# A change to a kernel

A Trainium2 kernel in raw Bass. Each change is traced through the code before it is run; then its result is given, and at the end why.

## The inputs

From the reference program:

~~~python
D_MODEL = 1024
BATCH = 1
SEQ = 1024
DEPTH = 1
DEC_BATCH = 8
DEC_SEQ = 4
PAST_LEN = 8192
PAGE_SIZE = 128
N_META = 16
N_BRANCH = 4
N_HEADS = 4
BRANCH_W = D_MODEL // N_BRANCH
HEAD_V = BRANCH_W // N_HEADS
HGRN_DK = HEAD_V
RWKV_N = HEAD_V
GLA_DK = HEAD_V // 2
MLSTM_DK = HEAD_V // 2
RWKV_W_LORA = D_MODEL // 16
RWKV_A_LORA = D_MODEL // 16
RWKV_G_LORA = D_MODEL // 8
RWKV_LN_EPS = 64e-5
GLA_GATE_RANK = 16
GLA_GATE_TAU = 16.0
CONV_W = 4
D_FF = 4 * D_MODEL
CHUNK = 64
EPS = 1e-6
HG_SIZES = (N_HEADS * HGRN_DK, N_HEADS * HGRN_DK, BRANCH_W, BRANCH_W)
RW_SIZES = (BRANCH_W, BRANCH_W, BRANCH_W, RWKV_W_LORA, RWKV_A_LORA, RWKV_G_LORA)
GL_SIZES = (N_HEADS * GLA_DK, N_HEADS * GLA_DK, BRANCH_W, GLA_GATE_RANK, BRANCH_W)
ML_SIZES = (2 * N_HEADS * MLSTM_DK, BRANCH_W, N_HEADS, N_HEADS, BRANCH_W)
RW_W = sum(RW_SIZES)
IN_SIZES = (sum(HG_SIZES), RW_W, sum(GL_SIZES), sum(ML_SIZES), N_BRANCH * D_MODEL)
IN_COLS = sum(IN_SIZES)
~~~

The reference program's inputs, by name, type and shape:

~~~text
x_prompt: float32 [1, 1024, 1024]
x_sample: float32 [8, 4, 1024]
state_hgrn: float32 [1, 8, 4, 64, 64]
state_rwkv: float32 [1, 8, 4, 64, 64]
state_rwkv_shift: float32 [1, 8, 1024]
state_gla: float32 [1, 8, 4, 32, 64]
state_mlstm_c: float32 [1, 8, 4, 32, 64]
state_mlstm_n: float32 [1, 8, 4, 32]
state_mlstm_m: float32 [1, 8, 4]
state_mlstm_conv: float32 [1, 8, 3, 256]
meta_tokens: float32 [16, 1024]
norm_mix: float32 [1, 1024]
norm_mlp: float32 [1, 1024]
norm_final: float32 [1024]
w_in: float32 [1, 1024, 7704]
hgrn_lb: float32 [1, 256]
hgrn_norm: float32 [1, 256]
rwkv_mu: float32 [1, 1024]
rwkv_w0: float32 [1, 256]
rwkv_w_up: float32 [1, 64, 256]
rwkv_a0: float32 [1, 256]
rwkv_a_up: float32 [1, 64, 256]
rwkv_g_up: float32 [1, 128, 256]
rwkv_k_k: float32 [1, 256]
rwkv_k_a: float32 [1, 256]
rwkv_r_k: float32 [1, 256]
rwkv_ln_w: float32 [1, 256]
rwkv_ln_b: float32 [1, 256]
gla_gate_up: float32 [1, 16, 128]
gla_gate_b: float32 [1, 128]
gla_norm: float32 [1, 256]
mlstm_conv_w: float32 [1, 4, 256]
mlstm_conv_b: float32 [1, 256]
mlstm_i_b: float32 [1, 4]
mlstm_f_b: float32 [1, 4]
mlstm_norm: float32 [1, 256]
w_branch: float32 [1, 4, 256, 1024]
w_out: float32 [1, 1024, 1024]
w_up: float32 [1, 1024, 4096]
w_down: float32 [1, 4096, 1024]
~~~

## The kernel

This version passes the check below. Parts that the changes do not touch are left out, as marked.

~~~python
import numpy as np
import concourse.bass as bass
from concourse import mybir
from contextlib import ExitStack
F32 = mybir.dt.float32
U8 = mybir.dt.uint8
ALU = mybir.AluOpType
ACT = mybir.ActivationFunctionType
AX = mybir.AxisListType
D, META, SEQ, NSEQ, DSEQ, FF = 1024, 16, 1024, 8, 4, 4096
P = 128
NP = META + SEQ
NT = NP + NSEQ * DSEQ
GRP = 358
W = 3 * GRP
TILES = NT // P
LASTW = NT - TILES * P
TAIL = NP - TILES * P
SEGS = 1 + NSEQ
KD = D // P
EPS, LN_EPS = 1e-6, 64e-5
DECAY = float(np.exp(-0.5))
HALVES = [1, 2, 4, 8, 16, 32, 64]
LHALVES = [1, 2, 4, 8]
BIG = 1e30
DEPTH = 1
O_HG, O_RW, O_GL, O_ML, O_GATE = 0, 1024, 2048, 2832, 3608
ML_T = [O_ML, O_ML + 128, O_ML + 520, O_ML + 648]
ML_V = [O_ML + 256, O_ML + 384]
GL_T = [O_HG, O_HG + 128, O_HG + 256, O_HG + 384, O_HG + 768, O_HG + 896,
        O_GL, O_GL + 128, O_GL + 528, O_GL + 656]
GL_V = [O_HG + 512, O_HG + 640, O_GL + 256, O_GL + 384]
RW_T = [O_RW + 128 * j for j in range(8)]
# ... lines 34 to 41 left out
def constants():
    s, t = np.arange(P)[:, None], np.arange(P)[None, :]
    seg = np.where(np.arange(P) < TAIL, 0, 1 + (np.arange(P) - TAIL) // DSEQ)
    same = seg[:, None] == seg[None, :]
    def pair(h):
        return ((s // (2 * h)) == (t // (2 * h))) & (s % (2 * h) < h) & (t % (2 * h) >= h)
    lv = [pair(h) for h in HALVES]
    ll = [pair(h) & same for h in LHALVES]
    f = {
        "eps": np.tile(np.array([[EPS, LN_EPS]]), (P, 1)),
# ... lines 52 to 65 stand in the diff
        "bd4_l": np.kron(np.eye(P, 4), np.ones((1, LASTW))),
    }
    u = {"lv": np.stack(lv + [s == t], 1), "lvt": np.stack([m.T for m in lv], 1),
         "ll": np.stack(ll + [s == t], 1)[:, :, :LASTW], "llt": np.stack([m.T for m in ll], 1)[:, :, :LASTW]}
    f = {k: v.reshape(P, -1).astype(np.float32) for k, v in f.items()}
    u = {k: v.reshape(P, -1).astype(np.float32) for k, v in u.items()}
    return f, u
SEMAPHORES = """
# ... lines 74 to 83 stand in the diff
""".split()
GL_ATT = [0, 2, 4, 1, 3, 6, 5, 7]
class Steps:
    def __init__(self, eng, sem):
        self.eng, self.sem, self.n, self.i = eng, sem, 0, None
    def did(self, ins):
        ins.then_inc(self.sem, 1)
        self.n += 1
    def settle(self):
        if self.i is None:
            self.eng.wait_ge(self.sem, self.n)
        else:
            self.eng.wait_ge(self.sem, self.i * self.per + self.n)
    def enter(self, i, per):
        self.i, self.per, self.start = i, per, self.n
    def leave(self, times):
        assert self.n - self.start == self.per, (self.n - self.start, self.per)
        self.n, self.i = self.start + self.per * times, None
def build(nc, A, OUT, fcols, ucols, fdim, udim):
    ctx = ExitStack()
    with ctx:
        def sb(name, cols, dt=F32):
            return ctx.enter_context(nc.sbuf_tensor(name, [P, cols], dt))
        sems = {name: ctx.enter_context(nc.semaphore(name)) for name in SEMAPHORES}
        def S(name):
            return sems[name]
        HT = sb("HT", KD * W)[:, :].rearrange("p (k t) -> p k t", k=KD)
        OT = sb("OT", 8 * W)[:, :].rearrange("p (k t) -> p k t", k=8)
        CF = sb("CF", fdim)
# ... lines 113 to 115 left out
        RING = sb("RING", 2 * 8 * P)[:, :].rearrange("p (u k c) -> p u k c", u=2, k=8)
        PSt = ctx.enter_context(nc.psum_tensor("PS", [P, 8 * 512], F32))
        def PS(b, lo=0, hi=512):
            return PSt[:, b * 512 + lo:b * 512 + hi]
# ... lines 120 to 124 left out
        def mask8(name, k, rows=P):
            o, n = ucols[name]
            w = {"lv": P, "lvt": P, "ll": LASTW, "llt": LASTW}[name]
            return CU[0:rows, o + k * w:o + (k + 1) * w]
# ... lines 129 to 134 stand in the diff
            def take(self, pattern=None, rows=P, **dims):
                n = 1
                for v in dims.values():
                    n *= v
                o = self.at
                self.at += n
                assert self.at <= NA, (self.at, NA)
                x = AR[0:rows, o:o + n]
                if len(dims) > 1:
                    names = " ".join(dims)
                    x = x.rearrange(f"p ({names}) -> p {names}", **dims)
                return x
        EPS_COL = {EPS: slice(0, 1), LN_EPS: slice(1, 2)}
        ident, ones, keep = const("ident"), const("ones"), const("keep")
        bd2 = const("bd_gl")[:, 0:P]
        def cols3(b):
            return PSt[:, b * 512:(b + 3) * 512].rearrange("p (g c) -> p g c", g=3)[:, :, 0:GRP]
        def row3(x):
            return x.rearrange("p (g c) -> p g c", g=3)
        def bc(x, shape):
            return x.to_broadcast(shape)
# ... lines 156 to 179 left out
        MATT = a.take(h=4, t=P)
# ... lines 181 to 199 left out
        GATT = a.take(h=8, t=P)
        GKH = a.take(c=3 * P)
        b = Arena(0)
        GSQ = b.take(h=8, c=64)
        GON = b.take(h=8, c=64)
        GTMP = a.take(c=512)
        GMS = a.take(k=2, h=8)
        SG = a.take(s=SEGS, c=512)
# ... lines 208 to 224 left out
        RA = a.take(g=2, t=W)
        RWL = a.take(g=2, t=W)
# ... lines 227 to 231 left out
        REC = a.take(g=2, t=TILES)
# ... lines 233 to 247 left out
        RPB = b.take(h=4, k=2, t=P)
        RPK = b.take(h=4, k=2, t=P)
        RTT = b.take(h=4, t=P)
        RTI = b.take(h=4, t=P)
        RM10 = b.at
        RM1 = b.take(h=4, t=P)
        RKB = b.take(c=512)
        RV = b.take(c=256)
        RRS = b.take(c=256)
        RUS = b.take(c=256)
        RY = b.take(h=4, c=64)
        RMS_ = b.take(k=4, h=4)
        RTM = Arena(b.at).take(c=256)
# ... lines 261 to 265 left out
        assert b.at <= RTMP0 + 12 * W, b.at - RTMP0 - 12 * W
# ... lines 267 to 274 stand in the diff
        HN = HT
        HN2 = OT
# ... lines 277 to 292 left out
        def pe_pair(e, p, ev):
            for u in range(2):
# ... lines 295 to 300 stand in the diff
                e.wait_ge(S(f"banks_free{u}"), ev + 1)
                for t in range(TILES + 1):
                    w = P if t < TILES else LASTW
# ... lines 304 to 307 left out
                last.then_inc(S(f"chunk_done{u}"), 1)
# ... lines 309 to 334 left out
        def rms_act(e, st, r, rst, src, ready=None):
            for k in range(KD):
# ... lines 337 to 340 left out
                e.activation(rms_sq[r][:, k % 2, :], src[:, k, :], ACT.Square,
                             scale=D ** -0.5).then_inc(S("sq_ready"), 1)
            e.wait_ge(S("sq_used"), (r + 1) * KD)
            rstd(e, st, row3(rst), cols3(0)).then_inc(S("rstd"), 1)
        def rstd(e, st, out, in_, eps=EPS):
# ... lines 346 to 348 left out
        def rms_dve(e, r, rst, src, dst, name, each=None):
            e.wait_ge(S("rstd"), r + 1)
            for k in range(KD):
                ins = e.scalar_tensor_tensor(dst[:, k, :], src[:, k, :], col(name, k), rst, ALU.mult, ALU.mult)
                if each is not None:
# ... lines 354 to 361 stand in the diff
            e.dma_start(CF[:, :], A["cf"]).then_inc(S("consts"), 16)
            e.dma_start(CUF, A["cu"]).then_inc(S("consts"), 16)
            e.dma_start(CC[:, :], A["cols"]).then_inc(S("consts"), 16)
            for k in range(KD):
                e.dma_start(XT[:, k, :], xs[k]).then_inc(S(f"x{k}"), 16)
            e.dma_start(WS, A["w_small"]).then_inc(S("ws"), 16)
# ... lines 368 to 380 left out
        def pool_program(e):
# ... lines 382 to 436 left out
            def rw_states(out):
                for h in range(4):
# ... lines 439 to 442 left out
                    else:
                        e.dma_start(RSTATE[r, 1:, c:c + 64], A["rw"][:, h].rearrange("s k v -> k s v")).then_inc(S("rw_in"), 16)
# ... lines 445 to 447 left out
            e.wait_ge(S("rw_final"), 1)
            rw_states(True)
            e.wait_ge(S("out"), 27 * 16)
# ... lines 451 to 464 stand in the diff
            e.wait_ge(S("spilled"), 16 * KD)
            barrier(e, 5)
            barrier(e, 6)
            for k in range(KD):
                if k >= 2:
                    e.wait_ge(S("res_used"), k - 1)
                e.dma_start(XJ[:, k % 2], A["x2"][k]).then_inc(S(f"xj{k % 2}"), 16)
        @block.gpsimd
        def _(e):
# ... lines 474 to 476 left out
        def _(e):
# ... lines 478 to 502 left out
            def ml_tile(n, w, last_tile):
# ... lines 504 to 514 left out
                att = MATT.rearrange("p h t -> p (h t)")
# ... lines 516 to 557 left out
            last.then_inc(S("gl_z"), 1)
            e.wait_ge(S("banks_free0"), 10 + 1)
            e.matmul(PS(0, 0, GRP), WGA[0:16, :], GA[0:16, 2 * GRP:W], start=True, stop=True).then_inc(S("gl_z"), 1)
            e.wait_ge(S("gl_go"), 1)
            def gl_tile(n, w, last_tile):
                x, q = (GXL, GEL) if last_tile else (GX, GE)
# ... lines 564 to 599 stand in the diff
                if last_tile:
# ... lines 601 to 609 left out
                    for s in range(SEGS):
                        b = [0, 1, 2, 3, 4][s // 2]
                        last = e.matmul(PS(b, (s % 2) * 256, (s % 2) * 256 + 256), GKH[0:w, 2 * P:3 * P],
                                        GVX[0:w, s, :], start=True, stop=True)
                    last.then_inc(S("gl_ds"), 1)
# ... lines 615 to 633 stand in the diff
            e.wait_ge(S("banks_free1"), 14 + 1)
            c = 0
            for kind in range(3):
                for g in range(2):
                    if c >= 2:
                        e.wait_ge(S("rw_lev"), c - 1)
# ... lines 640 to 646 left out
            for kind in range(2):
                for g in range(2):
                    e.wait_ge(S("rw_lev"), c - 1)
                    e.wait_ge(S("rw_hs"), 2 * kind + g + 1)
# ... lines 651 to 654 left out
                    c += 1
# ... lines 656 to 661 stand in the diff
                    rhs = RC[r, g:g + 3:2, 0:w]
# ... lines 663 to 666 left out
                tt, ti, m1 = (x.rearrange("p h t -> p (h t)") for x in (RTT, RTI, RM1))
                pb = RPB.rearrange("p h k t -> p (h k t)")
                pk = RPK.rearrange("p h k t -> p (h k t)")
                e.wait_ge(S("rw_t"), n * 14 + 2)
# ... lines 671 to 685 stand in the diff
                            e.transpose(PS(2, j * P, j * P + P)[0:w], RC[:, 4 + j, 0:w], ident)
# ... lines 687 to 698 stand in the diff
                            last = e.matmul(PS(5, h * 64, h * 64 + 64)[0:w], tt[0:w, h * w:h * w + w], RRS[0:w, h * 64:h * 64 + 64],
                                            start=True, stop=True)
                        last.then_inc(S("rw_u"), 1)
                    for h in range(4):
                        o = (2 * h + k) * w
                        e.matmul(PS(bank, h * 64, h * 64 + 64)[0:w], pk[0:w, o:o + w], RV[0:w, h * 64:h * 64 + 64],
                                 start=h == 0, stop=False, skip_group_check=True)
                    if k == 1:
# ... lines 707 to 713 stand in the diff
                        for s in range(ns):
# ... lines 715 to 719 left out
                if last_tile:
                    e.wait_ge(S("rw_vx"), 1)
                    for g in range(2):
# ... lines 723 to 728 left out
                        last.then_inc(S("rw_ds"), 1)
                        if g == 0:
# ... lines 731 to 738 stand in the diff
                for g in range(2):
# ... lines 740 to 746 left out
            with e.Fori(0, 4) as jj:
# ... lines 748 to 769 stand in the diff
                for u in range(2):
                    e.wait_ge(S(f"chunk_loaded{u}"), (i + P_OUT + 1) * 16)
# ... lines 772 to 776 left out
                    last.then_inc(S(f"chunk_done{u}"), 1)
# ... lines 778 to 812 left out
        def _(e):
            st = Steps(e, S("act_step"))
            e.dma_start(WGA[0:16, :], A["w_ga"]).then_inc(S("wga"), 16)
            rms_act(e, st, 0, RST, XT, lambda k: e.wait_ge(S(f"x{k}"), 16))
            e.wait_ge(S("small"), 1)
            e.activation(row3(GA[0:16, :]), cols3(3)[0:16], ACT.Copy)
            st.did(e.activation(row3(GA[32:36, :]), cols3(3)[32:36], ACT.Copy))
# ... lines 820 to 825 stand in the diff
            def pre_conv(g):
                def emit(b):
                    lo = 2 * GRP
# ... lines 829 to 905 left out
            e.wait_ge(S("gl_zz"), 1)
# ... lines 907 to 911 left out
            def gl_tile(n, w, last_tile):
# ... lines 913 to 924 stand in the diff
            st.leave(TILES)
            gl_tile(TILES, LASTW, True)
            barrier(e, 3)
            with e.Fori(0, 4) as i:
                e.wait_ge(S("chunk_done0"), i + P_RW + 1)
                e.activation(row3(R10[:, bass.ds(i * 2, 1), :].rearrange("p o t -> p (o t)")), cols3(0),
                             ACT.Copy).then_inc(S("banks_free0"), 1)
# ... lines 932 to 934 left out
            for c in range(6):
                e.wait_ge(S("rw_lor"), c + 1)
                g, src = c % 2, cols3(3 * (c % 2))
                dst = (RWL, RA)[c // 2][:, g] if c < 4 else OT[:, 2 + g]
# ... lines 939 to 955 left out
            e.wait_ge(S("rw_ex_used"), 2)
            e.activation(RE, RX, ACT.Exp, scale=-DECAY).then_inc(S("rw_ex"), 1)
            e.wait_ge(S("rw_go"), 1)
            def rw_tile(n, w, last_tile):
                src = R10[:, :, TILES * P:NT] if last_tile else R10[:, :, bass.ds(n * P, P)]
                e.wait_ge(S("rw_pre"), n + 1)
                e.activation(RC[:, :, 0:w], src, ACT.Copy).then_inc(S("rw_copied"), 1)
                nlev = len(LHALVES) if last_tile else len(HALVES)
# ... lines 964 to 974 stand in the diff
                e.activation(RUS[0:w], PS(5, 0, 256)[0:w], ACT.Copy).then_inc(S("rw_us"), 1)
                e.wait_ge(S("rw_yc"), n + 1)
                e.activation(RSQ[0:w], RY[0:w], ACT.Square, scale=0.125).then_inc(S("rw_sq"), 1)
                e.wait_ge(S("rw_ms"), n + 1)
                rstd(e, st, RMS_[0:w, 3], RMS_[0:w, 2], LN_EPS).then_inc(S("rw_rs"), 1)
            with e.Fori(0, TILES) as n:
                st.enter(n, 1)
                rw_tile(n, P, False)
# ... lines 983 to 993 stand in the diff
                with e.Fori(0, n) as i:
                    for u in range(2):
                        e.wait_ge(S(f"chunk_done{u}"), i + (P_UP + lo + 1))
                        dst = base[:, bass.ds(i * 2 + u, 1), :].rearrange("p o t -> p (o t)")
                        e.activation(row3(dst), cols3(3 * u), ACT.Relu).then_inc(S(f"banks_free{u}"), 1)
# ... lines 999 to 1002 left out
        def _(e):
            st = Steps(e, S("dve_step"))
            e.wait_ge(S("consts"), 48)
            e.tensor_copy(CU[:, :], CUF)
# ... lines 1007 to 1014 stand in the diff
            e.wait_ge(S("ml_if"), 1)
# ... lines 1016 to 1078 left out
            def ml_tile(n, w, last_tile):
# ... lines 1080 to 1082 left out
                neg = const("neg_l" if last_tile else "neg", w)
# ... lines 1084 to 1104 left out
                e.tensor_tensor(att, pq[0], x, ALU.mult).then_inc(S("ml_att"), 1)
# ... lines 1106 to 1120 left out
                e.tensor_tensor(m[5], m[4], m[2], ALU.mult).then_inc(S("ml_ms"), 1)
# ... lines 1122 to 1178 left out
            def gl_tile(n, w, last_tile):
                x, q = (GXL, GEL) if last_tile else (GX, GE)
                nl = 5 if last_tile else 8
# ... lines 1182 to 1213 left out
                e.tensor_tensor(xk, xk, bc(kt.unsqueeze(2), [P, 3, nl + 1, w]), ALU.mult).then_inc(S("gl_qk"), 1)
                att = GATT.rearrange("p h t -> p (h t)")[0:w, 0:8 * w].rearrange("p (h t) -> p h t", h=8)
                if last_tile:
                    st.did(e.memset(att, 0.0))
                    st.settle()
                for l in range(1, nl + 1):
# ... lines 1220 to 1237 stand in the diff
                        ins = e.scalar_tensor_tensor(SG[:, 0, lo:hi], SG[:, 0, lo:hi], x[:, g, 0, P - 1:P], GTMP[:, lo:hi], ALU.mult, ALU.add)
                    st.did(ins)
# ... lines 1240 to 1246 stand in the diff
                        lo, hi = (g * P, g * P + P) if g < 2 else (256, 512)
                        if g:
# ... lines 1249 to 1264 left out
                        if g < 2:
                            st.did(ins)
                            st.settle()
                            e.sem_inc(S("gl_dsu"), 1)
                            e.sem_inc(S("gl_vx"), 1)
                        else:
                            ins.then_inc(S("gl_final"), 1)
                e.wait_ge(S("gl_ot"), n + 1)
                for j in range(4):
# ... lines 1274 to 1280 stand in the diff
                gl_tile(n, P, False)
            st.leave(TILES)
            gl_tile(TILES, LASTW, True)
            barrier(e, 3)
# ... lines 1285 to 1292 stand in the diff
            e.tensor_copy(SHO[:, :, 0:1], z[:, :, NP - 1:NP])
# ... lines 1294 to 1345 left out
            e.tensor_tensor(R10[:, 2:4], z[:, 0:2], RE, ALU.mult).then_inc(S("rw_ex_used"), 1)
# ... lines 1347 to 1350 left out
            e.tensor_tensor(R10[:, 6:8], RA, RE, ALU.mult).then_inc(S("rw_ex_used"), 1)
# ... lines 1352 to 1356 left out
            e.sem_inc(S("rw_go"), 1)
            e.wait_ge(S("rw_lev"), 10)
            e.wait_ge(S("rw_ex"), 3)
            def rw_tile(n, w, last_tile):
# ... lines 1361 to 1365 left out
                ti, tt = v4(flat[0]), v4(flat[1])
                idw = ident[0:w, 0:w]
                pb = RPB.rearrange("p h k t -> p (h k t)")[0:w, 0:8 * w]
# ... lines 1369 to 1379 left out
                e.sem_inc(S("select_turn"), 1)
                mk = bc(mask8("ll" if last_tile else "lv", 0, w).unsqueeze(1), [w, 2, w])
                mkt = bc(mask8("llt" if last_tile else "lvt", 0, w).unsqueeze(1), [w, 2, w])
# ... lines 1383 to 1385 left out
                for j in range(2):
                    for (dst, bank) in ((pb, 0), (pk, 2)):
                        dst = dst.rearrange("p (i j c) -> p i j c", i=2, j=2)[:, :, j, :]
# ... lines 1389 to 1394 left out
                if last_tile:
                    e.wait_ge(S("rw_copied"), TILES + 1)
                    for k in range(2):
                        for g in range(2):
                            ins = e.tensor_tensor(RQX[:, k, g], bc(RC[:, 2 * k + g, 0:w].unsqueeze(1), [P, SEGS, w]),
                                                  const("ind_t").rearrange("p (s t) -> p s t", s=SEGS), ALU.mult)
# ... lines 1401 to 1412 stand in the diff
                st.settle()
                st.did(e.tensor_scalar(r[1], r[0], 1.0 / 64, None, ALU.mult))
                st.settle()
                e.tensor_tensor(RY[0:w], y, bc(r[1].unsqueeze(2), [w, 4, 64]), ALU.subtract).then_inc(S("rw_yc"), 1)
                if last_tile:
# ... lines 1418 to 1421 left out
                    for g in range(2):
# ... lines 1423 to 1430 left out
                            e.sem_inc(S("rw_dsu"), 1)
# ... lines 1432 to 1437 left out
                        else:
                            ins.then_inc(S("rw_final"), 1)
# ... lines 1440 to 1446 stand in the diff
                        sg = RSTATE[:, 0, g * P:g * P + P]
                        ins = e.scalar_tensor_tensor(sg, sg, REC2[:, g, bass.ds(n, 1)], RTM[:, g * P:g * P + P], ALU.mult, ALU.add)
                    st.did(ins)
                e.wait_ge(S("rw_sq"), n + 1)
                e.tensor_reduce(r[2], RSQ[0:w], AX.X, ALU.add).then_inc(S("rw_ms"), 1)
                e.wait_ge(S("rw_rs"), n + 1)
                e.tensor_tensor(RY[0:w], RY[0:w], bc(r[3].unsqueeze(2), [w, 4, 64]), ALU.mult).then_inc(S("rw_on"), 1)
# ... lines 1454 to 1459 left out
                for g in range(2):
                    ot = tile_of(OT[:, 2 + g])
                    ins = e.tensor_tensor(ot, tile_of(RBV[:, g]), ot, ALU.mult)
                ins.then_inc(S("rw_pre"), 1)
            with e.Fori(0, TILES) as n:
                st.enter(n, 7)
                rw_tile(n, P, False)
# ... lines 1467 to 1487 stand in the diff
                for u in range(2):
                    e.wait_ge(S(f"chunk_done{u}"), i + P_OUT + 1)
                    xr = row3(XR[:, bass.ds(i * 2 + u, 1), :].rearrange("p o t -> p (o t)"))
                    e.tensor_tensor(xr, cols3(3 * u), xr, ALU.add).then_inc(S("xr_ready"), 1)
                    e.wait_ge(S("xr_ready"), i * 2 + (u + 1))
                    e.sem_inc(S(f"banks_free{u}"), 1)
# ... lines 1494 to 1511 left out
def kernel(**inputs):
    import concourse.bacc as bacc
    from concourse.bass_utils import run_bass_kernel_spmd
    I = {k: np.asarray(v) for k, v in inputs.items()}
    assert I["hgrn_lb"].shape[0] == DEPTH == 1
    f32 = np.float32
    def chunk(w, c):
# ... lines 1519 to 1526 stand in the diff
    small = np.zeros((D, 68), f32)
# ... lines 1528 to 1540 left out
    def pack(parts):
        at, where = 0, {}
# ... lines 1543 to 1546 left out
    cfa, fcols = pack(cf)
# ... lines 1548 to 1567 left out
    feeds, A, OUT = {}, {}, {}
    for name, a in arrays.items():
        a = np.ascontiguousarray(a)
        feeds[f"in_{name}"] = a
# ... lines 1572 to 1577 stand in the diff
    o = {name: R[f"out_{name}"] for name in outs}
    y = o["yT"].reshape(D, NT).T
# ... lines 1580 to 1585 left out
    st = [both(a) for a in (o["hg"], rw, shift, o["gl"], o["mc"], o["mn"], o["mm"])]
# ... lines 1587 to 1590 left out
~~~

## The check

Each version is built for the chip and then run in the instruction-level simulator with its race detector on. The run must end, and the outputs must be finite and agree with the reference within bounds. A version can fail by a data race, a semaphore race, a deadlock, NaN or inf, wrong values, a read of memory that it has not written, or a refusal by the build. The simulator fills memory that was never written with NaN and refuses most reads of bytes that still belong to an earlier tile.

## Change 1, to the kernel above

~~~diff
--- before.py
+++ after.py
@@ -52,14 +52,14 @@
         "ident": np.eye(P), "ones": np.ones((P, P)),
         "bd_gl": np.concatenate([np.kron(np.eye(2), np.ones((64, 64)))] * 2
                                 + [np.kron(np.eye(4), np.ones((32, 64)))], 1),
-        "bd_ml": np.kron(np.eye(4), np.ones((32, 65))),
         "causal": np.stack([s < t, s <= t], 1),
         "causal_l": np.stack([(s < t) & same, (s <= t) & same], 1)[:, :, :LASTW],
-        "neg": np.where(s <= t, 0, -BIG), "neg_l": np.where((s <= t) & same, 0, -BIG)[:, :LASTW],
         "keep": np.tile((np.where(np.arange(W) < NP, np.arange(W) % P,
                                   (np.arange(W) - NP) % DSEQ) != 0)[None], (P, 1)),
         "ind_t": np.tile((np.arange(SEGS)[:, None] == seg[None, :LASTW])[None], (P, 1, 1)),
         "ind_p": (seg[:, None] == np.arange(SEGS)[None]) & (s < LASTW),
+        "bd_ml": np.kron(np.eye(4), np.ones((32, 65))),
+        "neg": np.where(s <= t, 0, -BIG), "neg_l": np.where((s <= t) & same, 0, -BIG)[:, :LASTW],
         "head4": np.kron(np.eye(4), np.ones((32, 1))),
         "sel4": (t // 32 == s) & (s < 4),
         "bd4": np.kron(np.eye(P, 4), np.ones((1, P))),
@@ -74,10 +74,10 @@
     act_step banks_free0 banks_free1 chunk_done0 chunk_done1 chunk_loaded0 chunk_loaded1 consts
     conv_ready dn_ready down0 down1 down_used0 down_used1 dve_step gl_att gl_ds gl_dsu gl_e
     gl_f gl_final gl_go gl_in gl_kh gl_kt gl_ln gl_o gl_on gl_ot gl_qk gl_qx gl_s gl_sq gl_vx gl_x
-    gl_z gl_zero gl_zz ht_ready mg_gate mg_proj mg_sig mg_used mix_ready ml_att ml_bc ml_conv
+    gl_z gl_zero gl_zz ht_ready mix_ready ml_att ml_bc ml_conv
     ml_copied ml_ds ml_dsu ml_e ml_final ml_gbd ml_go ml_if ml_in ml_kh ml_kt ml_ln ml_mt ml_o ml_on
     ml_ot ml_pre ml_qx ml_rows ml_s ml_sc ml_silu ml_sq ml_vx ml_x ml_zero out phase res_used
-    rstd ml_ms ml_rs gl_ms gl_rs rw_ms rw_rs select_turn rw_copied rw_ds rw_dsu rw_ex rw_ex_used rw_final rw_go rw_hs rw_in rw_kkr rw_kt rw_kv rw_lev
+    rstd ml_ms ml_rs gl_ms gl_rs rw_ms rw_rs select_turn gl_third gt_free gt_done gt_sent z0 z1 pz0 pz1 sig0 sig1 mul0 mul1 mix_add rw_copied rw_ds rw_dsu rw_ex rw_ex_used rw_final rw_go rw_hs rw_in rw_kkr rw_kt rw_kv rw_lev
     rw_lor rw_lora rw_m rw_m1 rw_mix rw_n rw_on rw_ot rw_pre rw_qx rw_r rw_rhs rw_s rw_sq rw_t rw_u
     rw_us rw_vx rw_w rw_wlx rw_y rw_yc rw_zero shift_ready small sq_ready spilled sq_used wb0 wb1 wb_used0
     wb_used1 wga ws x0 x1 x2 x3 x4 x5 x6 x7 xj0 xj1 xr xr_ready y_out y_ready
@@ -129,6 +129,7 @@
         def col(name, j=0, rows=P, lo=0):
             o, _ = COLS[name]
             return CC[lo:rows, o + j:o + j + 1]
+        ZS = CF[:, fcols["bd_ml"][0]:fcols["bd_ml"][0] + W]
         class Arena:
             def __init__(self, at=0):
                 self.at = at
@@ -267,8 +268,8 @@
         a = Arena(0)
         MIX = a.take(k=KD, t=W)
         WB = a.take(u=2, k=8, c=P)
-        GSIG = a.take(u=3, t=GRP)
-        GPR = a.take(u=3, t=GRP)
+        GZ = a.take(u=2, t=W)
+        GPR = a.take(u=3, t=W)
         XR = a.take(k=KD, t=W)
         SQ2 = a.take(u=2, t=W)
         RST2 = a.take(t=W)
@@ -295,6 +296,35 @@
                 e.wait_ge(S(f"chunk_loaded{u}"), (p + 1) * 16)
                 e.wait_ge(S(f"banks_free{u}"), ev + 1)
                 pe_chunk(e, u, 3 * u).then_inc(S(f"chunk_done{u}"), 1)
+        def gate_work(e, n, first_pair, first_tile):
+            for u in range(2):
+                for g in range(3):
+                    c = 3 * u + g
+                    if g == 0:
+                        e.wait_ge(S(f"chunk_loaded{u}"), (n + first_pair + 1) * 16)
+                    e.wait_ge(S("gt_free"), (n + first_tile) * 6 + (c + 1))
+                    for k in range(KD):
+                        last = e.matmul(PS(6 + c % 2, 0, GRP), RING[:, u, k, :], HT[:, k, g * GRP:(g + 1) * GRP],
+                                        start=k == 0, stop=k == KD - 1)
+                        if k == KD // 2 - 1:
+                            yield
+                    last.then_inc(S("gt_done"), 1)
+                    if g == 2:
+                        e.drain().then_inc(S(f"chunk_done{u}"), 1)
+                    yield
+        def gate_out(e, n, c, first_tile):
+            u, g = c // 3, c % 3
+            if g == 0:
+                e.wait_ge(S("gt_sent"), ((n + first_tile) * 2 + (u + 1)) * 16)
+            e.wait_ge(S("gt_done"), (n + first_tile) * 6 + (c + 1))
+            e.activation(ZS[:, g * GRP:(g + 1) * GRP], PS(6 + c % 2, 0, GRP), ACT.Copy).then_inc(S("gt_free"), 1)
+            if g == 2:
+                e.wait_ge(S("gt_free"), (n + first_tile) * 6 + (c + 3))
+                e.dma_start(A["gates"][bass.ds(n * 2 + (2 * first_tile + u), 1)].rearrange("o p t -> (o p) t"),
+                            ZS).then_inc(S("gt_sent"), 16)
+        def steps(work, k):
+            for _ in range(k):
+                next(work, None)
         def pe_vpair(e, p, ev):
             for u in range(2):
                 e.wait_ge(S(f"chunk_loaded{u}"), (p + 1) * 16)
@@ -354,8 +384,9 @@
                     each(ins)
             return ins
         rms_sq = [SQB, SQ2, SQ3]
-        P_ML, P_GL, P_RW = 0, 3, 10
-        P_MERGE, P_OUT, P_UP, P_DOWN = 14, 30, 34, 50
+        P_ML, P_GL, P_G1, P_RW, P_G2 = 0, 3, 10, 18, 22
+        P_OUT, P_UP, P_DOWN = 30, 34, 50
+        EV_RW = 10
         EV_OUT, EV_UP = 14, 18
         @block.sync
         def _(e):
@@ -451,14 +482,24 @@
             barrier(e, 4)
             def wb(j, u):
                 e.dma_start(WB[:, u], A["w_br"][bass.ds(j, 1)].rearrange("o p k c -> (o p) k c")).then_inc(S(f"wb{u}"), 16)
+            def zrow(r, u):
+                e.dma_start(GZ[:, u], A["gates"][bass.ds(r, 1)].rearrange("o p t -> (o p) t")).then_inc(S(f"z{u}"), 16)
+            e.wait_ge(S("gt_sent"), (1 + 4 * KD) * 16)
             for u in range(2):
                 wb(u, u)
+                zrow(u, u)
             for k in range(KD):
                 e.dma_start(XR[:, k, :], xs[k]).then_inc(S("xr"), 16)
+            for c in range(2, 8):
+                e.wait_ge(S(f"mul{c % 2}"), c // 2 + 1)
+                zrow(c, c % 2)
             with e.Fori(1, 4) as jj:
-                for u in range(2):
-                    e.wait_ge(S(f"wb_used{u}"), jj)
-                    wb(jj * 2 + u, u)
+                for c in range(8):
+                    if c % 4 == 0:
+                        e.wait_ge(S(f"wb_used{c // 4}"), jj)
+                        wb(jj * 2 + c // 4, c // 4)
+                    e.wait_ge(S(f"mul{c % 2}"), jj * 4 + (c // 2 + 1))
+                    zrow(jj * 8 + c, c % 2)
             e.wait_ge(S("xr_ready"), 8)
             for k in range(KD):
                 e.dma_start(A["x2"][k], XR[:, k, :]).then_inc(S("spilled"), 16)
@@ -564,36 +605,41 @@
                 nl = 5 if last_tile else 8
                 v = GV[0:w, TILES] if last_tile else GV[0:w, bass.ds(n, 1)].rearrange("p o c -> p (o c)")
                 att = GATT.rearrange("p h t -> p (h t)")[0:w, 0:8 * w]
+                gate = gate_work(e, n, P_G1, 0) if not last_tile else iter(())
+                steps(gate, 8)
                 e.wait_ge(S("gl_qk"), n + 1)
                 for l in range(1, nl + 1):
                     if l >= 3:
                         e.wait_ge(S("gl_att"), n * 8 + l - 2)
-                    for a_ in range(8):
+                    for a_ in (6, 0, 1, 2, 3, 4, 5, 7):
                         h = GL_ATT[a_]
                         if h < 4:
                             r, g = slice(64 * (h % 2), 64 * (h % 2) + 64), h // 2
                         else:
                             r, g = slice(32 * (h - 4), 32 * (h - 4) + 32), 2
-                        bank, c = (a_ // 3, a_ % 3) if a_ < 6 else (a_ - 4, 0)
-                        o = (4 * (l % 2) + bank) * 512 + c * w
+                        o = (3 * (l % 2) + a_ // 3) * 512 + (a_ % 3) * w
+                        if a_ == 7:
+                            e.wait_ge(S("gl_third"), n * 8 + l)
                         last = e.matmul(PSt[0:w, o:o + w], x[r, g, l, 0:w], q[r, g, l, 0:w], start=True, stop=True)
+                        if a_ == 6:
+                            last.then_inc(S("gl_third"), 1)
                     last.then_inc(S("gl_s"), 1)
                 e.wait_ge(S("gl_att"), n * 8 + nl)
                 for g in range(3):
-                    last = e.transpose(PS(4, g * P, g * P + P)[0:w], x[:, g, nl + 1, 0:w], ident)
+                    last = e.transpose(PS(2, g * P, g * P + P)[0:w], x[:, g, nl + 1, 0:w], ident)
                 last.then_inc(S("gl_kt"), 1)
                 if last_tile:
                     e.wait_ge(S("gl_qx"), 1)
                 for h in range(8):
                     ao = GL_ATT.index(h) * w
-                    e.matmul(PS(5, h * 64, h * 64 + 64)[0:w], att[:, ao:ao + w], v[:, h * 64:h * 64 + 64],
+                    e.matmul(PS(3, h * 64, h * 64 + 64)[0:w], att[:, ao:ao + w], v[:, h * 64:h * 64 + 64],
                              start=h == 0, stop=False, skip_group_check=True)
                 for g in range(3):
                     lo, hi = (g * P, g * P + P) if g < 2 else (256, 512)
                     ns = SEGS if last_tile else 1
                     for s in range(ns):
                         qs = GQX[:, g, s, :] if last_tile else q[:, g, 0, 0:w]
-                        last = e.matmul(PS(5, lo, hi)[0:w], qs, SG[:, s, lo:hi], start=False, stop=s == ns - 1,
+                        last = e.matmul(PS(3, lo, hi)[0:w], qs, SG[:, s, lo:hi], start=False, stop=s == ns - 1,
                                         skip_group_check=True)
                 last.then_inc(S("gl_o"), 1)
                 e.wait_ge(S("gl_kh"), n + 1)
@@ -615,19 +661,21 @@
                 else:
                     for g in range(3):
                         lo, hi = (g * P, g * P + P) if g < 2 else (256, 512)
-                        last = e.matmul(PS(6, lo, hi), GKH[0:w, g * P:g * P + P], v[:, lo:hi], start=True, stop=True)
+                        last = e.matmul(PS(4, lo, hi), GKH[0:w, g * P:g * P + P], v[:, lo:hi], start=True, stop=True)
                     last.then_inc(S("gl_ds"), 1)
+                steps(gate, 2)
                 e.wait_ge(S("gl_on"), n + 1)
                 on = GON.rearrange("p h c -> p (h c)")
                 for j in range(4):
-                    last = e.transpose(PS(7, j * P, j * P + w), on[0:w, j * P:j * P + P], ident[0:w, 0:w])
+                    last = e.transpose(PS(5, j * P, j * P + w), on[0:w, j * P:j * P + P], ident[0:w, 0:w])
                 last.then_inc(S("gl_ot"), 1)
+                steps(gate, 12)
             with e.Fori(0, TILES) as n:
                 gl_tile(n, P, False)
             gl_tile(TILES, LASTW, True)
             barrier(e, 3)
             with e.Fori(0, 4) as i:
-                pe_pair(e, i + P_RW, i + P_RW)
+                pe_pair(e, i + P_RW, i + EV_RW)
             e.wait_ge(S("rw_w"), 48)
             e.wait_ge(S("rw_lora"), 1)
             e.wait_ge(S("banks_free0"), 14 + 1)
@@ -656,6 +704,7 @@
             e.wait_ge(S("rw_go"), 1)
             def rw_tile(n, w, last_tile):
                 levels = LHALVES if last_tile else HALVES
+                gate = gate_work(e, n, P_G2, TILES) if not last_tile else iter(())
                 e.wait_ge(S("rw_copied"), n + 1)
                 for h in range(4):
                     r, g = slice(64 * (h % 2), 64 * (h % 2) + 64), h // 2
@@ -671,15 +720,16 @@
                 nlev = len(levels)
                 for l in range(1, nlev):
                     for h in range(4):
-                        last = e.matmul(PS(5, h * w, h * w + w)[0:w], pb[0:w, 2 * h * w:2 * h * w + w], ti[0:w, h * w:h * w + w],
+                        last = e.matmul(PS(4, h * w, h * w + w)[0:w], pb[0:w, 2 * h * w:2 * h * w + w], ti[0:w, h * w:h * w + w],
                                         start=True, stop=True)
                     last.then_inc(S("rw_m"), 1)
+                    steps(gate, 1)
                     e.wait_ge(S("rw_m1"), n * 6 + l)
                     for h in range(4):
-                        last = e.matmul(PS(7, h * w, h * w + w)[0:w], m1[0:w, h * w:h * w + w], tt[0:w, h * w:h * w + w], start=True, stop=True)
+                        last = e.matmul(PS(0, h * w, h * w + w)[0:w], m1[0:w, h * w:h * w + w], tt[0:w, h * w:h * w + w], start=True, stop=True)
                     last.then_inc(S("rw_n"), 1)
                     for h in range(4):
-                        last = e.matmul(PS(6, h * w, h * w + w)[0:w], tt[0:w, h * w:h * w + w], m1[0:w, h * w:h * w + w], start=True, stop=True)
+                        last = e.matmul(PS(1, h * w, h * w + w)[0:w], tt[0:w, h * w:h * w + w], m1[0:w, h * w:h * w + w], start=True, stop=True)
                     last.then_inc(S("rw_n"), 1)
                     if l == 1:
                         for j in range(4):
@@ -687,12 +737,13 @@
                         for j in range(2):
                             last = e.transpose(PS(3, j * P, j * P + P)[0:w], RC[:, 8 + j, 0:w], ident)
                         last.then_inc(S("rw_kt"), 1)
+                    steps(gate, 1)
                     e.wait_ge(S("rw_t"), n * 14 + 2 + 2 * l)
                 e.wait_ge(S("rw_kv"), n + 1)
                 if last_tile:
                     e.wait_ge(S("rw_qx"), 1)
                 for k in range(2):
-                    bank = 4 if k == 0 else 6
+                    bank = 4 if k == 0 else 1
                     if k == 1:
                         e.wait_ge(S("rw_r"), n + 1)
                         for h in range(4):
@@ -707,7 +758,7 @@
                         e.wait_ge(S("rw_us"), n + 1)
                         for h in range(4):
                             o = (2 * h + 1) * w
-                            e.matmul(PS(6, h * 64, h * 64 + 64)[0:w], pb[0:w, o:o + w], RUS[0:w, h * 64:h * 64 + 64],
+                            e.matmul(PS(1, h * 64, h * 64 + 64)[0:w], pb[0:w, o:o + w], RUS[0:w, h * 64:h * 64 + 64],
                                      start=False, stop=False, skip_group_check=True)
                     ns = SEGS if last_tile else 1
                     for g in range(2):
@@ -731,8 +782,8 @@
                             e.wait_ge(S("rw_dsu"), 1)
                 else:
                     for g in range(2):
-                        e.matmul(PS(7, g * P, g * P + P), RKB[:, g * P:g * P + P], RV[:, g * P:g * P + P], start=True, stop=False)
-                        last = e.matmul(PS(7, g * P, g * P + P), RKB[:, 256 + g * P:256 + g * P + P], RUS[:, g * P:g * P + P],
+                        e.matmul(PS(0, g * P, g * P + P), RKB[:, g * P:g * P + P], RV[:, g * P:g * P + P], start=True, stop=False)
+                        last = e.matmul(PS(0, g * P, g * P + P), RKB[:, 256 + g * P:256 + g * P + P], RUS[:, g * P:g * P + P],
                                         start=False, stop=True)
                     last.then_inc(S("rw_ds"), 1)
                 e.wait_ge(S("rw_on"), n + 1)
@@ -748,22 +799,13 @@
                 for v in range(2):
                     e.wait_ge(S(f"wb{v}"), (jj + 1) * 16)
                     for br in range(4):
-                        u = br % 2
-                        pair = 2 * v + br // 2
-                        e.wait_ge(S(f"chunk_loaded{u}"), (jj * 4 + (P_MERGE + pair + 1)) * 16)
+                        u, c = br % 2, 4 * v + br
+                        e.wait_ge(S(f"mul{u}"), jj * 4 + (c // 2 + 1))
                         for tg in range(3):
-                            c = (v * 4 + br) * 3 + tg
-                            b = 2 * (c % 3)
-                            cs = slice(tg * GRP, (tg + 1) * GRP)
-                            e.wait_ge(S("mg_used"), jj * 24 + (c + 1))
-                            for k in range(KD):
-                                last = e.matmul(PS(b, 0, GRP), RING[:, u, k, :], HT[:, k, cs], start=k == 0, stop=k == KD - 1)
-                            last.then_inc(S("mg_gate"), 1)
                             for k in range(2):
-                                last = e.matmul(PS(b + 1, 0, GRP), WB[:, v, 2 * br + k, :], OT[:, 2 * br + k, cs],
-                                                start=k == 0, stop=k == 1)
-                            last.then_inc(S("mg_proj"), 1)
-                        e.drain().then_inc(S(f"chunk_done{u}"), 1)
+                                last = e.matmul(PS(3 * u + tg, 0, GRP), WB[:, v, 2 * br + k, :],
+                                                OT[:, 2 * br + k, tg * GRP:(tg + 1) * GRP], start=k == 0, stop=k == 1)
+                        last.then_inc(S(f"pz{u}"), 1)
                     e.drain().then_inc(S(f"wb_used{v}"), 1)
             e.wait_ge(S("mix_ready"), 1)
             with e.Fori(0, 4) as i:
@@ -820,6 +862,8 @@
             st.did(e.activation(row3(GA[64:68, :]), cols3(3)[64:68], ACT.Copy))
             barrier(e, 1)
             e.sem_inc(S("banks_free0"), 1)
+            e.sem_inc(S("gt_free"), 2)
+            e.sem_inc(S("gt_sent"), 16)
             e.wait_ge(S("ml_zero"), 1)
             e.wait_ge(S("ml_in"), 11 * 16)
             fdec = FP[:, :, NP + 3:].rearrange("p g (q c) -> p g q c", q=NSEQ)
@@ -913,12 +957,18 @@
                 x = GXL if last_tile else GX
                 e.wait_ge(S("gl_x"), n + 1)
                 e.activation(x, x, ACT.Exp).then_inc(S("gl_e"), 1)
+                if not last_tile:
+                    for c in range(4):
+                        gate_out(e, n, c, 0)
                 e.wait_ge(S("gl_kt"), n + 1)
-                e.activation(GKH[0:w, :], PS(4, 0, 3 * P)[0:w], ACT.Copy).then_inc(S("gl_kh"), 1)
+                e.activation(GKH[0:w, :], PS(2, 0, 3 * P)[0:w], ACT.Copy).then_inc(S("gl_kh"), 1)
                 e.wait_ge(S("gl_o"), n + 1)
-                e.activation(GSQ.rearrange("p h c -> p (h c)")[0:w], PS(5)[0:w], ACT.Square, scale=0.125).then_inc(S("gl_sq"), 1)
+                e.activation(GSQ.rearrange("p h c -> p (h c)")[0:w], PS(3)[0:w], ACT.Square, scale=0.125).then_inc(S("gl_sq"), 1)
                 e.wait_ge(S("gl_ms"), n + 1)
                 rstd(e, st, GMS[0:w, 1], GMS[0:w, 0]).then_inc(S("gl_rs"), 1)
+                if not last_tile:
+                    for c in range(4, 6):
+                        gate_out(e, n, c, 0)
             with e.Fori(0, TILES) as n:
                 st.enter(n, 1)
                 gl_tile(n, P, False)
@@ -964,11 +1014,15 @@
                 m1 = RM1.rearrange("p h t -> p (h t)")[0:w, 0:4 * w]
                 for l in range(1, nlev):
                     e.wait_ge(S("rw_m"), n * 6 + l)
-                    e.activation(m1, PS(5, 0, 4 * w)[0:w], ACT.Copy).then_inc(S("rw_m1"), 1)
+                    e.activation(m1, PS(4, 0, 4 * w)[0:w], ACT.Copy).then_inc(S("rw_m1"), 1)
+                    if l >= 2 and not last_tile:
+                        gate_out(e, n, l - 2, TILES)
                     if l == 1:
                         e.wait_ge(S("rw_kt"), n + 1)
                         e.activation(RKB[0:w], PS(2)[0:w], ACT.Copy)
                         e.activation(RV[0:w], PS(3, 0, 256)[0:w], ACT.Copy).then_inc(S("rw_kv"), 1)
+                if not last_tile:
+                    gate_out(e, n, 5, TILES)
                 e.wait_ge(S("rw_rhs"), n + 1)
                 e.activation(RRS[0:w], PS(4, 0, 256)[0:w], ACT.Copy).then_inc(S("rw_r"), 1)
                 e.wait_ge(S("rw_u"), n + 1)
@@ -983,11 +1037,11 @@
             st.leave(TILES)
             rw_tile(TILES, LASTW, True)
             barrier(e, 4)
-            with e.Fori(0, 8) as jj:
-                for c in range(12):
-                    e.wait_ge(S("mg_gate"), jj * 12 + (c + 1))
-                    e.wait_ge(S("mg_used"), jj * 12 + (c + 1))
-                    e.activation(GSIG[:, c % 3], PS(2 * (c % 3), 0, GRP), ACT.Sigmoid).then_inc(S("mg_sig"), 1)
+            with e.Fori(0, 4) as jj:
+                for c in range(8):
+                    u = c % 2
+                    e.wait_ge(S(f"z{u}"), (jj * 4 + (c // 2 + 1)) * 16)
+                    e.activation(GZ[:, u], GZ[:, u], ACT.Sigmoid).then_inc(S(f"sig{u}"), 1)
             rms_act(e, st, 1, RST2, XR, lambda k: e.wait_ge(S("xr_ready"), k + 1))
             barrier(e, 5)
             for r, (lo, n, base) in enumerate(((0, 12, ACTA), (12, 4, HT))):
@@ -1007,8 +1061,9 @@
             rms_dve(e, 0, RST, XT, HT, "norm_mix").then_inc(S("ht_ready"), 1)
             barrier(e, 1)
             e.sem_inc(S("banks_free1"), 1)
-            e.sem_inc(S("mg_used"), 3)
             e.sem_inc(S("down_used0"), 1)
+            e.sem_inc(S("mul0"), 1)
+            e.sem_inc(S("mul1"), 1)
             e.sem_inc(S("down_used1"), 1)
             e.sem_inc(S("ml_pre"), 1)
             e.sem_inc(S("rw_pre"), 1)
@@ -1220,18 +1275,18 @@
                     if l >= 2:
                         e.wait_ge(S("gl_att"), n * 8 + l - 1)
                     e.wait_ge(S("gl_s"), n * 8 + l)
-                    ps = PSt[0:w, 4 * (l % 2) * 512:4 * (l % 2 + 1) * 512].rearrange("p (b c) -> p b c", b=4)
+                    ps = PSt[0:w, 3 * (l % 2) * 512:3 * (l % 2 + 1) * 512].rearrange("p (b c) -> p b c", b=3)
                     m = mask8("ll" if last_tile else "lv", l - 1, w)
                     e.sem_inc(S("select_turn"), 1)
                     for j in range(2):
                         e.copy_predicated(att[:, 3 * j:3 * j + 3], bc(m.unsqueeze(1), [w, 3, w]),
                                           ps[:, j, 0:3 * w].rearrange("p (h t) -> p h t", h=3))
-                    e.copy_predicated(att[:, 6:8], bc(m.unsqueeze(1), [w, 2, w]), ps[:, 2:4, 0:w]).then_inc(S("gl_att"), 1)
+                    e.copy_predicated(att[:, 6:8], bc(m.unsqueeze(1), [w, 2, w]), ps[:, 2, 0:2 * w].rearrange("p (h t) -> p h t", h=2)).then_inc(S("gl_att"), 1)
                 e.wait_ge(S("gl_kh"), n + 1) if last_tile else None
                 bdm = const("bd_gl")
                 if not last_tile:
                     e.wait_ge(S("gl_ds"), n + 1)
-                    st.did(e.tensor_tensor(GTMP, PS(6), bdm, ALU.mult))
+                    st.did(e.tensor_tensor(GTMP, PS(4), bdm, ALU.mult))
                     st.settle()
                     for g in range(3):
                         lo, hi = (g * P, g * P + P) if g < 2 else (256, 512)
@@ -1240,7 +1295,7 @@
                 e.wait_ge(S("gl_sq"), n + 1)
                 e.tensor_reduce(GMS[0:w, 0], GSQ[0:w], AX.X, ALU.add).then_inc(S("gl_ms"), 1)
                 e.wait_ge(S("gl_rs"), n + 1)
-                o = PS(5).rearrange("p (h c) -> p h c", h=8)[0:w]
+                o = PS(3).rearrange("p (h c) -> p h c", h=8)[0:w]
                 e.tensor_tensor(GON[0:w], o, bc(GMS[0:w, 1].unsqueeze(2), [w, 8, 64]), ALU.mult).then_inc(S("gl_on"), 1)
                 if last_tile:
                     for g in range(3):
@@ -1274,7 +1329,7 @@
                     slot = (0, 1, 4, 5)[j]
                     ot = tile_of(OT[:, slot])
                     c = col("hgrn_norm", j) if j < 2 else col("gla_norm", j - 2)
-                    ins = e.scalar_tensor_tensor(ot, PS(7, j * P, j * P + w), c, ot, ALU.mult, ALU.mult)
+                    ins = e.scalar_tensor_tensor(ot, PS(5, j * P, j * P + w), c, ot, ALU.mult, ALU.mult)
                 st.did(ins)
             with e.Fori(0, TILES) as n:
                 st.enter(n, 4)
@@ -1285,8 +1340,8 @@
             with e.Fori(0, 4) as i:
                 e.wait_ge(S("chunk_done1"), i + P_RW + 1)
                 e.tensor_copy(row3(R10[:, bass.ds(i * 2 + 1, 1), :].rearrange("p o t -> p (o t)")), cols3(3)).then_inc(S("banks_free1"), 1)
-            e.wait_ge(S("banks_free0"), 15)
-            e.wait_ge(S("banks_free1"), 15)
+            e.wait_ge(S("banks_free0"), EV_RW + 5)
+            e.wait_ge(S("banks_free1"), EV_RW + 5)
             e.wait_ge(S("rw_w"), 48)
             z = R10[:, 0:8]
             zd = z[:, :, NP:NT].rearrange("p s (q c) -> p s q c", c=DSEQ)
@@ -1401,12 +1456,12 @@
                     ins.then_inc(S("rw_qx"), 1)
                 nlev = len(LHALVES) if last_tile else len(HALVES)
                 for l in range(1, nlev):
-                    for q, (dst, bank, mk) in enumerate(((tt, 7, "ll" if last_tile else "lv"), (ti, 6, "llt" if last_tile else "lvt"))):
+                    for q, (dst, bank, mk) in enumerate(((tt, 0, "ll" if last_tile else "lv"), (ti, 1, "llt" if last_tile else "lvt"))):
                         e.wait_ge(S("rw_t"), n * 14 + 2 * l)
                         e.wait_ge(S("rw_n"), n * 12 + 2 * l)
                         e.sem_inc(S("select_turn"), 1)
                         e.copy_predicated(dst, bc(mask8(mk, l, w).unsqueeze(1), [w, 4, w]), v4(PS(bank, 0, 4 * w))).then_inc(S("rw_t"), 1)
-                y = PS(6, 0, 256).rearrange("p (h c) -> p h c", h=4)[0:w]
+                y = PS(1, 0, 256).rearrange("p (h c) -> p h c", h=4)[0:w]
                 r = [RMS_[0:w, k] for k in range(4)]
                 e.wait_ge(S("rw_y"), n + 1)
                 st.did(e.tensor_reduce(r[0], y, AX.X, ALU.add))
@@ -1440,7 +1495,7 @@
                 else:
                     e.wait_ge(S("rw_ds"), n + 1)
                     for g in range(2):
-                        ins = e.scalar_tensor_tensor(RTM[:, g * P:g * P + P], PS(7, g * P, g * P + P), REC[:, g, bass.ds(n, 1)], bd2, ALU.mult, ALU.mult)
+                        ins = e.scalar_tensor_tensor(RTM[:, g * P:g * P + P], PS(0, g * P, g * P + P), REC[:, g, bass.ds(n, 1)], bd2, ALU.mult, ALU.mult)
                     st.did(ins)
                     st.settle()
                     for g in range(2):
@@ -1467,21 +1522,21 @@
             st.leave(TILES)
             rw_tile(TILES, LASTW, True)
             barrier(e, 4)
-            with e.Fori(0, 8) as j:
-                st.enter(j, 9)
-                for c in range(12):
-                    br, tg = c // 3, c % 3
-                    e.wait_ge(S("mg_sig"), j * 12 + (c + 1))
-                    e.wait_ge(S("mg_proj"), j * 12 + (c + 1))
-                    mix = MIX[:, bass.ds(j, 1), tg * GRP:(tg + 1) * GRP].rearrange("p o t -> p (o t)")
+            with e.Fori(0, 4) as jj:
+                for c in range(8):
+                    u, br = c % 2, c % 4
+                    e.wait_ge(S(f"sig{u}"), jj * 4 + (c // 2 + 1))
+                    e.wait_ge(S(f"pz{u}"), jj * 4 + (c // 2 + 1))
+                    mix = MIX[:, bass.ds(jj * 2 + c // 4, 1), :].rearrange("p o t -> p (o t)")
                     if br == 0:
-                        e.tensor_tensor(mix, PS(2 * (c % 3) + 1, 0, GRP), GSIG[:, c % 3], ALU.mult).then_inc(S("mg_used"), 1)
+                        e.tensor_tensor(row3(mix), cols3(3 * u), row3(GZ[:, u]), ALU.mult).then_inc(S(f"mul{u}"), 1)
                     else:
-                        e.tensor_tensor(GPR[:, c % 3], PS(2 * (c % 3) + 1, 0, GRP), GSIG[:, c % 3], ALU.mult).then_inc(S("mg_used"), 1)
-                        e.wait_ge(S("mg_used"), j * 12 + (c + 4))
-                        st.did(e.tensor_tensor(mix, mix, GPR[:, c % 3], ALU.add))
-                        st.settle()
-            st.leave(8)
+                        if br >= 2:
+                            e.wait_ge(S("mix_add"), jj * 6 + (3 * (c // 4) + br - 1))
+                        e.tensor_tensor(row3(GPR[:, br - 1]), cols3(3 * u), row3(GZ[:, u]), ALU.mult).then_inc(S(f"mul{u}"), 1)
+                        e.wait_ge(S(f"mul{u}"), jj * 4 + (c // 2 + 2))
+                        e.tensor_tensor(mix, mix, GPR[:, br - 1], ALU.add).then_inc(S("mix_add"), 1)
+            e.wait_ge(S("mix_add"), 24)
             e.sem_inc(S("mix_ready"), 1)
             e.wait_ge(S("xr"), 16 * KD)
             with e.Fori(0, 4) as i:
@@ -1519,8 +1574,8 @@
         return w[:, c:c + P].reshape(KD, P, P).transpose(1, 0, 2)
     w_in, w_br, w_out = I["w_in"][0], I["w_branch"][0], I["w_out"][0]
     w_up, w_down = I["w_up"][0], I["w_down"][0]
-    chunks = [chunk(w_in, c) for c in ML_T + ML_V + GL_T + GL_V + RW_T]
-    chunks += [chunk(w_in, O_GATE + b * D + j * P) for j in range(KD) for b in range(4)]
+    gates = [O_GATE + b * D + j * P for j in range(KD) for b in range(4)]
+    chunks = [chunk(w_in, c) for c in ML_T + ML_V + GL_T + GL_V + gates[:16] + RW_T + gates[16:]]
     chunks += [chunk(w_out, j * P) for j in range(KD)]
     chunks += [chunk(w_up, j * P) for j in range(FF // P)]
     chunks += [chunk(w_down[c * D:(c + 1) * D], j * P) for j in range(KD) for c in range(4)]
@@ -1572,6 +1627,7 @@
         A[name] = nc.dram_tensor(f"in_{name}", a.shape, mybir.dt.from_np(a.dtype), kind="ExternalInput").ap()
     for name, shape in outs.items():
         OUT[name] = nc.dram_tensor(f"out_{name}", shape, F32, kind="ExternalOutput").ap()
+    A["gates"] = nc.dram_tensor("gates", (32, P, W), F32, kind="Internal").ap()
     A["x2"] = nc.dram_tensor("residual", (KD, P, W), F32, kind="Internal").ap()
     build(nc, A, OUT, fcols, ucols, cfa.shape[1], cua.shape[1])
     R = run_bass_kernel_spmd(nc, [feeds], core_ids=[0]).results[0]
~~~

### Trace

1. Hunks in order.
 - Constants: `bd_ml`, `neg`, `neg_l` move behind `ind_p`.
 - Semaphores: the four `mg_*` go; `gl_third`, `gt_*`, `z*`, `pz*`, `sig*`, `mul*`, `mix_add` come in.
 - `ZS` aliases CF from `bd_ml` for W columns.
 - Arena: `GZ` is 2W wide and `GPR` 3W.
 - `gate_work` (PE) and `gate_out` (ACT) use banks 6 and 7.
 - Pair numbers change, and `EV_RW` is new.
 - The pool program reads gate rows back.
 - GL banks: scores in 0-5, kt 2, o 3, ds 4, ot 5.
 - RW banks: m 4, n 0 and 1, y 1, ds 0.
 - Merge is rewritten on PE, ACT and DVE. Chunk order changes, and a DRAM tensor `gates` is added.

2. Sizes: NT = 1072, TILES = 8, LASTW = 48, W = 1074. From `bd_ml` on: 260 + 128 + 48 + 4 + 128 + 512 + 192 = 1272 columns, so `ZS` stays inside CF if `pack` keeps dict order. Could it destroy a constant still in use? `ident`, `ones`, `bd_gl`, `keep`, `causal`, `ind_t` and `ind_p` lie before it. The printed `neg` use is in `ml_tile`. Uses of `sel4`, `bd4` and `head4` are in omitted lines. `ZS` is first written in the GL tiles.

3. Chunk pairs: ML 6 chunks = 3 pairs; GL 14 = 7, up to 10; 16 gates = 8, up to 18; RW 8 = 4, up to 22; 16 gates, up to 30; then OUT. All constants match. Gate row `n*2 + 2*first_tile + u` runs 0-15, then 16-31, in the order j*4+b. Bank releases do not count gates: RW starts at 10 and ends at 14, and DVE waits for `EV_RW + 5` = 15, as before.

4. Generator: six c values with two yields each make 12. GL tile steps are 8 + 2 + 12, which exhausts it. RW has six levels with two steps each, exactly 12; the twelfth `next` passes the last `gt_done` and the drain. So `chunk_done` rises by one per u per tile.

5. `gt_free` starts at 2. PE at n=0: c=0 needs 1, c=1 needs 2, c=2 needs 3, which is ACT's c=0 copy from the same bank 6. At n=7, c=5 needs 48; after 46 copies the value is 48, the last being c=3 on bank 7. The ACT DMA waits for `c+3`: at c=2 that is 5 = 2+3, so all three copies have completed. `gt_sent` starts at 16; the next u=1 copy needs 32, so `ZS` is not overwritten under its DMA. At RW n=0 the need is 17*16 = 272 = 16 + 16*16. The pool waits for 33*16, all 32 rows, before reading DRAM. This respects the DMA page of the Trainium skill, where only the full increment says that data landed. The same page wants a DMA semaphore at 0 at its first DMA; here it is preset to 16 by `sem_inc`, once and before any DMA, so every threshold still has one meaning.

6. Deadlock in GL? PE emits c=0..3 before `gl_qk`. c=2 needs ACT's c=0, which comes after `gl_x` and exp; `gl_x` comes from DVE's preparation. ACT's c=3 needs PE's c=3, already ahead of the blocked `gl_qk`. c=4 follows `gl_ds`, c=5 follows `gl_ot`, and ACT takes both after its rstd. No cycle. In RW, PE level l does c=l-1 and needs ACT's c=l-3, done at ACT level l-1; ACT at level l takes c=l-2, issued at PE level l-1. No cycle either.

7. GL scores: heads a_=6 and 7 start at rows 32 and 96 and now share bank 2 (or 5). The PSUM page of the Trainium skill says two row tiles into one bank may collide. PE issues 6 first and increments `gl_third` on its completion; 7 waits for `n*8+l`. Counts: 64 after eight tiles, then 65-69. Closed by that wait. a_=0..2 all start at row 0 and a_=3..5 all at row 64. The DVE view `ps[:, 2, 0:2*w]` matches the two columns.

8. GL reuse: kt in bank 2 follows `gl_att n*8+nl`; o in bank 3 also follows it. Tile n+1 level 1 writes banks 3-5 after `gl_qk`, which DVE posts after its reads of 3, 4 and 5. Bank 2 at level 2 follows PE's `gl_kh` wait.

9. Last GL tile: does ds for g=2, in banks 0-4, overwrite o in bank 3? DVE reads o into GON before its g loop, and PE's g=2 round should be held by `gl_dsu`, which DVE raises after g=1. The PE wait and the banks of g=0 and 1 stand in omitted lines. Nine blocks of 128 fit three banks, but that cannot be read here.

10. RW: m goes to bank 4, and `rw_m1` orders ACT's read before the next m or the rhs. n goes to banks 0 and 1: the m matmul already waits for `rw_t` at n*14+2, which DVE posts after its reads from there. Y in bank 1 follows `rw_t` at n*14+14. ds in bank 0 follows the last select. The next tile's products in banks 0-3 wait for `rw_copied`, behind `rw_pre`, which DVE posts at its tile's end. Last-tile ds banks and the `ot` bank are omitted; `rw_vx` gates the former.

11. Merge: `mul0` and `mul1` start at 1. PE c=0 needs 1, c=2 needs 2; jj=3, c=7 needs 16 = 1+15. `zrow` for jj=1, c=0 needs 5 = 1+4. `z{u}` has one DMA in flight per buffer. ACT's sigmoid waits for z; DVE waits for `sig` and `pz`. The pool issues rows 2-7 before `wb(2)`, and PE needs `wb(2)` only at jj=1: no cycle.

12. DVE adds: at c=1 the add waits for `mul1` ≥ 2 only, while mix came from c=0 under `mul0`. Both are DVE ops in a strict FIFO with c=0 earlier, so completion of the c=1 multiply covers it. c=2 waits for `mix_add` 1, c=3 for 2; c=6 for 4, c=7 for 5. GPR[:,0] rewritten at c=5 was read by add 1, covered. The end wait is 24 = 4*6.

13. Arena: 8592 + 2048 + 2148 + 3222 + 8592 + 2148 + 1074 = 27824 columns; NA is not shown, though RW takes at least R10 plus RTMP's 12W plus 4W, about 26W = 27924 if R10 is ten rows.

14. Nothing printed fails. The riskiest new access is the shared third score bank, closed by `e.wait_ge(S("gl_third"), n * 8 + l)`; after it come the last-tile banks, resting on omitted waits. Forecast: it passes.

Verdict before the run: it passes the check (chance of passing: 77 in 100).

### Result

The version passed the check.

## Why change 1 passed

A near version failed with a data race:

~~~text
RaceCondition: Single-core race (core 0)
READ(gates) without proper synchronization with prior op WRITE(gates) that updates gt_sent to 528, but this READ only waited on gt_sent >= 512. Both are SDMA packets (numbered per (queue, engine) ring, over the whole run, in the order their producers registered them): prior is packets on HWDGE queue of Activation (qActDynamicHW) engines 0,1,2,3,4,5,6,7,8,9,10,11,12,13,14,15 (#32 on engine 0); current is packets on SWDGE queue 0 (qPoolDynamic) engines 0,1,2,3,4,5,6,7,8,9,10,11,12,13,14,15 (#100 on engine 0): different DMA queues, and nothing but a waited semaphore orders packets across queues.  [cut]
[cut]
~~~

From that version to this one:

~~~diff
--- before.py
+++ after.py
@@ -485,4 +485,5 @@
             def zrow(r, u):
                 e.dma_start(GZ[:, u], A["gates"][bass.ds(r, 1)].rearrange("o p t -> (o p) t")).then_inc(S(f"z{u}"), 16)
+            e.wait_ge(S("gt_sent"), (1 + 4 * KD) * 16)
             for u in range(2):
                 wb(u, u)
~~~

The easiest break is the trip through DRAM. ACT writes 32 gate rows on its HWDGE queue, `A["gates"]`, and the later program reads them back with `zrow` on the SWDGE queue that the message names. `gt_sent` is preset to 16 and each row adds 16, so all rows have landed at 16 + 32*16 = 528. The line `e.wait_ge(S("gt_sent"), (1 + 4 * KD) * 16)` waits for exactly 528 before the first `zrow`.

The near version lacks only that line. Its message names a write that brings `gt_sent` to 528 and a read that had waited only for 512. In `gate_out` the last such wait is at n = 7, c = 3 of the RW tiles, before the `ZS` copy for the final row: ((7 + 8)*2 + 2)*16 = 512. It likely reached the reader through `barrier(e, 4)`. Nothing there covered the final DMA, which is issued after it.

The deciding rule is in the message: nothing but a waited semaphore orders packets across queues. The Trainium skill's DMA page agrees: a dependent DMA must wait for the full completion count of the earlier one. Whether a chip would read stale rows in the near version was not run.

The trace in hindsight. The forecast was right. Step 5 decided it: it counted 33*16 = 528 for all 32 rows and named the wait before the read-back, although step 14 ranked the shared score bank as the riskiest access.

Steps 2, 9, 10 and 13 rested partly on left-out lines: other uses of the constants under `ZS`, the last-tile GL and RW banks, the RW output bank, and the arena limit with a guessed ten rows for R10. The pass settles these for the simulator and the build only. The preset of `gt_sent` noted in step 5 also passed there; the chip was not run.

To carry over. When a change spills rows to DRAM from one queue and reads them back from another, check that the reader waits for the full count, preset plus 16 per DMA. A wait that only frees the staging buffer stops one DMA short.
